# A change to a kernel

A Trainium2 kernel in raw Bass. Each change is traced through the code before it is run; then its result is given, and at the end why.

## The inputs

From the reference program:

~~~python
D_MODEL = 1024
BATCH = 1
SEQ = 512
DEPTH = 2
DEC_BATCH = 8
DEC_SEQ = 8
PAST_LEN = 256
PAGE_SIZE = 128
D_MIX = D_MODEL
D_CONV = D_MIX // 4
N_HEADS = 8
HEAD_DIM = 64
N_KV = 2
GROUP = N_HEADS // N_KV
D_ATT = N_HEADS * HEAD_DIM
D_POOL = D_MIX - D_CONV - D_ATT
N_POOL = 4
POOL_GD = D_POOL // N_POOL
POOL_WINDOWS = (2, 4, 8, 16)
POOL_MAX = 16
CONV_W = 31
L_BLK = 64
TOP_N = 16
WINDOW = 512
Q_BLOCK = 128
DEC_Q_BLOCK = 1
FORCE = 1e4
NEG = -1e30
TINY = 1e-30
ATT_SCALE = HEAD_DIM ** -0.5
D_FF = 2816
N_EXPERTS = 8
TOP_K = 2
D_FF_E = 1408
ALPHA = (2 * DEPTH) ** 0.25
BETA = (8 * DEPTH) ** -0.25
LN_EPS = 1e-5
OFF_GLU = 2 * D_CONV
OFF_Q = OFF_GLU + D_ATT
OFF_KC = OFF_Q + 2 * N_KV * HEAD_DIM
OFF_KS = OFF_KC + 2 * N_KV * HEAD_DIM
OFF_KW = OFF_KS + 2 * N_KV * HEAD_DIM
OFF_GATE = OFF_KW + 3 * N_HEADS
D_IN = OFF_GATE + D_POOL
IN_SPLITS = (OFF_GLU, OFF_Q, OFF_KC, OFF_KS, OFF_KW, OFF_GATE)
kernel_name = 'hymba_conv_nsa_pool_deepnorm_step'
~~~

The reference program's inputs, by name, type and shape:

~~~text
x_prompt: float32 [1, 512, 1024]
x_sample: float32 [8, 8, 1024]
cache_cmp_kv: float32 [2, 20, 128, 2, 2, 64]
cache_slc_kv: float32 [2, 20, 128, 2, 2, 64]
cache_swa_kv: float32 [2, 8, 256, 2, 2, 64]
state_conv: float32 [2, 8, 30, 256]
state_pool: float32 [2, 8, 15, 256]
page_table: int32 [8, 2]
ln_in_g: float32 [1024]
ln_in_b: float32 [1024]
w_in: float32 [2, 1024, 2072]
b_in: float32 [2, 2072]
conv_dw_w: float32 [2, 31, 256]
conv_dw_b: float32 [2, 256]
conv_ln_g: float32 [2, 256]
conv_ln_b: float32 [2, 256]
conv_pw_w: float32 [2, 256, 256]
conv_pw_b: float32 [2, 256]
cmp_pe: float32 [2, 2, 64, 64]
cmp_w: float32 [2, 2, 4096, 64]
pool_w: float32 [2, 4, 64, 64]
pool_scale: float32 [2, 256]
w_out: float32 [2, 1024, 1024]
b_out: float32 [2, 1024]
ln1_g: float32 [2, 1024]
ln1_b: float32 [2, 1024]
ln2_g: float32 [2, 1024]
ln2_b: float32 [2, 1024]
ffn_w_gu: float32 [1, 1024, 5632]
ffn_w_dn: float32 [1, 2816, 1024]
moe_w_router: float32 [1, 1024, 8]
moe_b_router: float32 [1, 8]
moe_w_gu: float32 [1, 8, 1024, 2816]
moe_w_dn: float32 [1, 8, 1408, 1024]
~~~

## The kernel

This version passes the check below. Parts that the changes do not touch are left out, as marked.

~~~python
import concourse.bass as bass
import numpy as np
from concourse import mybir
from contextlib import ExitStack
F32 = mybir.dt.float32
F32R = mybir.dt.float32r
I32 = mybir.dt.int32
ALU = mybir.AluOpType
ACT = mybir.ActivationFunctionType
AX = mybir.AxisListType
P = 128
D = 1024
KD = D // P
SEQ, NB, TB = 512, 8, 8
NS = NB * TB
TOK = SEQ + NS
HALF = TOK // 2
DEPTH = 2
HD, NKV, GRP = 64, 2, 4
NH = NKV * GRP
PAST, PAGE = 256, 128
NPG = PAST // PAGE
LB = 64
NBP, NBS = SEQ // LB, PAST // LB
NBLK = NBP + NB * NBS
CW, PW = 31, 16
# ... lines 27 to 29 left out
DFF, DFE, NE = 2816, 1408, 8
NFC = DFF // 256
NEC = 6
# ... lines 33 to 42 left out
def columns(widths):
    at, out = 0, {}
# ... lines 45 to 48 left out
PAR, NPAR = columns([("bin", 17), ("cw", 2 * CW), ("cb", 2), ("clg", 2), ("clb", 2), ("pwb", 2), ("psc", 2),
# ... lines 50 to 74 left out
def in_order(eng, own):
    counts = {}
    def done(ins, event=own, start=0):
        ins.then_inc(event, 1)
        counts[id(event)] = counts[id(event)] + 1 if id(event) in counts else 1
        eng.wait_ge(event, start + counts[id(event)])
    return done
def program(nc, a):
# ... lines 83 to 85 left out
    with ctx:
        def sb(name, width, rows=P, dt=F32):
            return ctx.enter_context(nc.sbuf_tensor(name, [rows, width], dt))
# ... lines 89 to 91 left out
        H = sb("h", KD * TOK)
        MHI = in_place_of_next("mixed_high", KD * TOK)
        X = sb("x", KD * TOK)
        HHI = in_place_of_next("h_high", KD * TOK)
        YT = sb("yt", KD * TOK)
        WHI = in_place_of_next("w_high", 4096)
        WR = [sb("w0", 4096), sb("w1", 4096)]
        WLO = in_place_of_next("w_low", 4096)
        WR.append(sb("w2", 4096))
# ... lines 101 to 107 stand in the diff
        UE = sb("uext", 2 * (UP + NB * US))
        GLO = in_place_of_next("hidden_low", KD * TOK)
        PA = sb("parena", 5632)
        BIAS = sb("bias", NH * SEQ)
        PAR_ = sb("par", DEPTH * NPAR + 2 * KD)
        CON_ = sb("con", NCON)
        MEAN = sb("mean", P)
        MEANC = sb("meanc", P)
        CCT = sb("cct", 2 * NBLK)
        VC = sb("vc", P, rows=NBLK)
        PC = sb("pc", 2 * NBLK)
        SM = sb("sm", 96)
        BQ = sb("bq", 4 * DEPTH)
        PT = sb("pages", NB * NPG, rows=1, dt=I32)
        SLOT = sb("slot", 10, dt=I32)
        TASK = sb("task", 2 * NT + 1, rows=1, dt=I32)
        PS = ctx.enter_context(nc.psum_tensor("ps", [P, 8, 512], F32))
# ... lines 125 to 129 left out
        conv = X[:, 0:2 * TOK].rearrange("p (c n) -> p c n", c=2)
        sig = X[:, 2 * TOK:4 * TOK].rearrange("p (c n) -> p c n", c=2)
        pooled = sig
        ext = X[:, 4 * TOK:4 * TOK + 2 * EXT].rearrange("p (c n) -> p c n", c=2)
        gT = X[0:24, 4 * TOK + 2 * EXT:5 * TOK + 2 * EXT]
        wgate = X[:, 5 * TOK + 2 * EXT:5 * TOK + 2 * EXT + 192].rearrange("p (k n) -> p k n", k=KD)
        gx = YT[0:24, 4 * EXT + 96:4 * EXT + 96 + NPAIR * P]
        win_a = YT[:, 0:2 * EXT].rearrange("p (c n) -> p c n", c=2)
        win_b = YT[:, 2 * EXT:4 * EXT].rearrange("p (c n) -> p c n", c=2)
# ... lines 139 to 149 stand in the diff
        ptr = PA[:, 4096:5632].rearrange("p (s n) -> p s n", s=3)
        MIXED = (0, 1, 6, 7, 2, 3, 4, 5)
        tiles = lambda t: t[:, :].rearrange("p (k n) -> p k n", k=KD)
        h_parts = tiles(HHI), tiles(HLO)
        mixed_parts = tiles(MHI), tiles(GLO)
        hid_parts = tuple(t[:, 0:4 * TOK].rearrange("p (s k n) -> p s k n", s=2, k=2) for t in (GHI, GLO))
        hid = PA[:, 5 * TOK:6 * TOK]
        piece_raw = [WR[1][:, D * i:D * (i + 1)] for i in range(4)]
        piece_parts = [(WHI[:, D * i:D * (i + 1)], WLO[:, D * i:D * (i + 1)]) for i in range(4)]
        silu = PA[:, 4 * TOK:5 * TOK]
        sq = PA[:, 5 * TOK:7 * TOK].rearrange("p (s n) -> p s n", s=2)
        std = PA[:, 7 * TOK:8 * TOK]
# ... lines 162 to 165 left out
        bias = BIAS[:, :].rearrange("p (h n) -> p h n", h=NH)
        cct = CCT[:, :].rearrange("p (c n) -> p c n", c=2)
# ... lines 168 to 186 left out
        def par(name, l, n=0, rows=P):
            at = l * NPAR + PAR[name] + n
            return PAR_[0:rows, at:at + 1]
        def z_pair(name):
            return 2 * (ZI[name] % 4)
        def pair(name, rows=P):
            b = z_pair(name)
            return PS[0:rows, b:b + 2, 0:HALF]
        def less(s, j, n=1):
            return SM[:, 5 * s + j:5 * s + j + n]
        def total(s, j, n=1):
            return SM[:, 64 + 5 * s + j:64 + 5 * s + j + n]
        def flat(ap):
            return ap.rearrange("p (a n) -> p a n", a=2)
        def pieces(name, rows=slice(0, P)):
            b = z_pair(name)
            return [(PS[rows, b, 0:HALF], 0, HALF), (PS[rows, b + 1, 0:SEQ - HALF], HALF, SEQ),
                    (PS[rows, b + 1, SEQ - HALF:HALF], SEQ, TOK)]
        def ev(name):
            return ctx.enter_context(nc.semaphore(name))
        def freed(name):
            n = ZI[name]
# ... lines 209 to 215 stand in the diff
        z_full = ev("z_full")
        act_own, dve_own, pool_own = (ctx.enter_context(nc.semaphore(n)) for n in ("act_own", "dve_own", "pool_own"))
        consts_in, x_in = (ctx.enter_context(nc.semaphore(n)) for n in ("consts_in", "x_in"))
        states_in, pages_in, mixw_in = (ctx.enter_context(nc.semaphore(n)) for n in ("states_in", "pages_in", "mixw_in"))
        pair_in = [ctx.enter_context(nc.semaphore(f"pair_in{i}")) for i in range(2)]
        pt_in, out_kv, out_state, out_past = (ctx.enter_context(nc.semaphore(n)) for n in ("pt_in", "out_kv", "out_state", "out_past"))
        ones_set, qz_zeroed, zeros_set = ev("ones_set"), ev("qz_zeroed"), ev("zeros_set")
        ln_centered, ln_squared, ln_sq_used, ln_scaled, ln_out = (
            ev(n) for n in ("ln_centered", "ln_squared", "ln_sq_used", "ln_scaled", "ln_out"))
        z_free = {"act": ev("z_free_act"), "dve": ev("z_free_dve"), "lnc": ln_centered}
        conv_done, pooled_ready = (ev(n) for n in ("conv_done", "pooled_ready"))
        s_full, s_read, p_max, p_exp, p_ready, t_full, t_out, av_done, o_out = (
            ev(n) for n in ("s_full", "s_read", "p_max", "p_exp", "p_ready", "t_full", "t_out", "av_done", "o_out"))
        h_scaled, gate_spread = ev("h_scaled"), ev("gate_spread")
        slot_ready, task_ready, route_masks = (ev(n) for n in ("slot_ready", "task_ready", "route_masks"))
        moe_rb, moe_in, xd_zero, scattered = (ctx.enter_context(nc.semaphore(n)) for n in ("moe_rb", "moe_in", "xd_zero", "scattered"))
        x_loaded, y_stored, lnrow_in = (ctx.enter_context(nc.semaphore(n)) for n in ("x_loaded", "y_stored", "lnrow_in"))
        x_turned, xT_ready, e_full, e_silu, e_hid, eT_full, eT_ready, e_down, e_yout = (
            ctx.enter_context(nc.semaphore(n)) for n in ("x_turned", "xT_ready", "e_full", "e_silu", "e_hid", "eT_full",
# ... lines 235 to 237 left out
        y_gathered = [ctx.enter_context(nc.semaphore(f"y_gathered{i}")) for i in range(2)]
        gate_exp, var_ready, dev_ready, stats_ready, normalized, gained, h_alpha = (
            ev(n) for n in ("gate_exp", "var_ready", "dev_ready", "stats_ready", "normalized", "gained", "h_alpha"))
# ... lines 241 to 257 stand in the diff
                pieces_of["o", m, l] = len(piece_read)
                piece_read.append(f"o{m}.{l}")
            for c in range(NFC + 1 if l == 0 else 0):
# ... lines 261 to 289 left out
        def _(sp):
            sp.dma_start(x, a["xt"]).then_inc(x_in, 16)
            sp.dma_start(PAR_[:, :], a["par"]).then_inc(consts_in, 16)
            sp.dma_start(CON_[:, :], a["con"]).then_inc(consts_in, 16)
            sp.dma_start(PT[:, :], a["page_table"]).then_inc(pt_in, 16)
            sp.dma_start(BIAS[:, :], a["bias"]).then_inc(consts_in, 16)
            def load_w(key, src, n=4096):
                c = chunk_of[key]
                if c >= 3:
                    done, count = chunk_read[c - 3]
                    sp.wait_ge(done, count)
                if key == ("glu", 1):
                    sp.wait_ge(z_full, ZI[f"fd{KD - 1}.{NFC - 1}"] + 1)
                sp.dma_start(WR[c % 3][:, 0:n], src).then_inc(w_loaded[c % 3], 16)
# ... lines 304 to 316 left out
            def load_piece(l, p):
                if p >= 4:
                    sp.wait_ge(w_low, p - 3)
                if p == pieces_start[l]:
                    sp.wait_ge(z_full, ZI[f"cmp1.{l}"] + 1)
                sp.dma_start(piece_raw[p % 4], a["split_w"][p]).then_inc(piece_in[p % 4], 16)
            for l in range(DEPTH):
                load_w(("glu", l), a["w_in"][l, 0])
                load_w(("kcks", l), a["w_in"][l, 2])
                load_w(("kwp", l), a["w_in"][l, 1])
# ... lines 327 to 334 left out
                for c in range(2):
                    sp.dma_start(ue[:, c, UP:].rearrange("p (b n) -> p b n", b=NB)[:, :, 0:CW - 1],
                                 a["state_conv"][l, :, c]).then_inc(states_in, 16)
# ... lines 338 to 356 stand in the diff
                    load_piece(l, p)
                load_pair(l, 1)
                load_pair(l, 2)
# ... lines 360 to 366 stand in the diff
            sp.dma_start(MC[:, MCON["rb"]:MCON["rb"] + NE], a["rb_row"].broadcast_to([P, NE])).then_inc(moe_rb, 16)
            sp.wait_ge(z_full, ZI["o7.1"] + 1)
            for i in range(2):
                sp.dma_start(lnrow[:, i, :], a["ln_rows"][i:i + 1, :].broadcast_to([P, D])).then_inc(lnrow_in, 16)
            sp.wait_ge(z_full, ZI["o7.1"] + 1)
            def load_up(e, c, t):
                k = NWC + c
                slot = WR[k % 3]
                wide = 4096 if c < NEC - 1 else 2048
                at = slice(0, 1) if t is None else bass.ds(e, 1)
                src = a["moe_gu"][at, c] if c < NEC - 1 else a["moe_gu_last"][at]
                if t is not None:
                    sp.wait_ge(e_full, t * NEC + (c + 1))
                sp.dma_start(slot[:, 0:wide], src.rearrange("a p n -> (a p) n")).then_inc(w_loaded[k % 3], 16)
# ... lines 381 to 385 left out
            with sp.Fori(0, T) as t:
                e = sp.value_load(TASK[0:1, bass.ds(t, 1)], min_val=0, max_val=NE - 1)
                e_next = sp.value_load(TASK[0:1, bass.ds(t + 1, 1)], min_val=0, max_val=NE - 1)
                for c in range(NEC):
# ... lines 390 to 397 left out
                    sp.dma_start(CA[:, (k % 2) * 2048:(k % 2) * 2048 + kk * D],
                                 src.rearrange("a p n -> (a p) n")).then_inc(d_loaded[k % 2], 16)
            for t in range(5):
                r = P if t < 4 else NS
                sp.wait_ge(fin_ready, t + 1)
                sp.dma_start(a["out_y"][t * P:t * P + r, :], xf[0:r, t % 2, :]).then_inc(out_y[t % 2], 16)
# ... lines 404 to 410 stand in the diff
            done = in_order(pool, pool_own)
            done(nc.gpsimd.memset(MEAN[:, :], 1.0 / D))
            done(nc.gpsimd.memset(MEANC[:, :], 1.0 / (2 * P)), ones_set)
            done(nc.gpsimd.memset(ue[:, :, 0:CW - 1], 0.0))
            done(nc.gpsimd.memset(SM[:, :], 0.0))
            done(nc.gpsimd.memset(QA[:, :], 0.0), qz_zeroed)
            pool.wait_ge(consts_in, 48)
            for l in range(DEPTH):
                pool.wait_ge(states_in, 16 * 5 * (l + 1))
                for c in range(2):
                    pool.wait_ge(z_free["dve"], freed(f"a{c}.{l}"))
                    pool.dma_start(a["out_conv_p"][l, c], ue[:, c, SEQ:UP]).then_inc(out_state, 16)
                    pool.dma_start(a["out_conv_s"][l, c],
                                   ue[:, c, UP:].rearrange("p (b n) -> p b n", b=NB)[:, :, TB:US]).then_inc(out_state, 16)
                    pool.wait_ge(z_free["act"], freed(f"p{c}.{l}"))
                    pool.dma_start(a["out_pool_p"][l, c], ext[:, c, SEQ:EP]).then_inc(out_state, 16)
# ... lines 427 to 431 left out
            pool.wait_ge(av_done, T_L * DEPTH)
# ... lines 433 to 436 left out
            for t in range(5):
                r = P if t < 4 else NS
                pool.wait_ge(z_free["act"], freed(f"ht{t}"))
# ... lines 440 to 476 left out
        def _(act):
# ... lines 478 to 480 left out
            def free_z(ins):
                done(ins, z_free["act"])
# ... lines 483 to 501 left out
            def norm(lm, lv, src, dst, K, gname, bname, l, func):
                squares(lm, src, K, sq)
                deviation(lv, std)
                affine(lm, src, dst, K, gname, bname, l, func)
            eps = SM[:, 42:43]
            act.wait_ge(qz_zeroed, 1)
            done(nc.scalar.activation(eps, SM[:, 41:42], ACT.Copy, bias=EPS))
            act.wait_ge(consts_in, 48)
            norm("lm", "lv", x, h, KD, None, None, 0, ACT.Identity)
            for l in range(DEPTH):
                for c in range(2):
                    wait_z(f"g{c}.{l}")
                    free_z(nc.scalar.activation(flat(sig[:, c, :]), pair(f"g{c}.{l}"), ACT.Sigmoid, bias=par("bin", l, c)))
                for c, name in enumerate(("ck", "cv")):
                    wait_z(f"{name}.{l}")
# ... lines 517 to 529 stand in the diff
                    act.dma_start(a["out_kv"][l, 2 + n], kvz[:, 2 + n, :]).then_inc(out_kv, 16)
                for n, name in enumerate(("wk", "wv")):
# ... lines 532 to 537 stand in the diff
                        if hi <= SEQ:
                            done(nc.scalar.activation(ext[:, c, PW - 1 + lo:PW - 1 + hi], ps, ACT.Identity, bias=par("bin", l, 6 + c)))
                        else:
                            free_z(nc.scalar.activation(
                                ext[:, c, EP:].rearrange("p (b n) -> p b n", b=NB)[:, :, PW - 1:],
                                ps.rearrange("p (b n) -> p b n", b=NB), ACT.Identity, bias=par("bin", l, 6 + c)))
                wait_z(f"gate.{l}")
                free_z(nc.scalar.activation(flat(gT), pair(f"gate.{l}", 24), ACT.Sigmoid, bias=par("bin", l, 16, 24)))
                for a_ in range(NPAIR):
                    src = gT[:, SEQ + 2 * TB * a_:SEQ + 2 * TB * (a_ + 1)].rearrange("p (b n) -> p b n", b=2)
                    ins = nc.scalar.activation(gx[:, a_ * P:(a_ + 1) * P].rearrange("p (b h n) -> p b h n", b=2, h=NH),
                                               src.unsqueeze(2).to_broadcast([24, 2, NH, TB]), ACT.Copy)
# ... lines 550 to 568 left out
                def split_high(l, p):
                    if p < pieces_start[l] + 4:
                        wait_z(f"cmp1.{l}")
# ... lines 572 to 578 left out
                def turned(copies):
# ... lines 580 to 583 left out
                    for i, (dst, src) in enumerate(copies(n)):
                        ins = nc.scalar.activation(dst, src, ACT.Copy)
# ... lines 586 to 590 left out
                def exps(u, kind):
                    act.wait_ge(p_max, l * U_L + u + 1)
                    s, pc = u % 4, pcmp[u // 2 % 2]
                    if kind == "prompt":
# ... lines 595 to 597 left out
                        for j in range(GRP):
                            ins = nc.scalar.activation(pr[s][:, j, 0:(i + 1) * P], pr[s][:, j, 0:(i + 1) * P], ACT.Exp,
                                                       bias=less(s, j), accum_out=total(s, j))
# ... lines 601 to 604 left out
                    else:
                        if kind == 0:
                            done(nc.scalar.activation(pc[:, 0:NBLK], pc[:, 0:NBLK], ACT.Exp, bias=less(s, 4), accum_out=total(s, 4)))
                        done(nc.scalar.activation(pr[s][:, 0, 0:PAST + NS], pr[s][:, 0, 0:PAST + NS], ACT.Exp,
                                                  bias=less(s, 0), accum_out=total(s, 0)), p_exp)
# ... lines 610 to 638 left out
                if l == 0:
                    for c in range(NFC + 1):
                        for m in range(2 if c < NFC else 0):
                            wait_z(f"fg{m}.{c}")
                            if 2 * c + m >= 1:
                                act.wait_ge(z_free["dve"], freed(f"fu{1 - m}.{c - 1 + m}"))
# ... lines 645 to 697 left out
        def _(dve):
# ... lines 699 to 702 left out
            def free_z(ins):
                done(ins, z_free["dve"])
# ... lines 705 to 708 left out
            def scale(lv, src, K, std_):
                dve.wait_ge(z_free["act"], freed(lv))
# ... lines 711 to 721 left out
            for l in range(DEPTH):
                if l == 1:
                    dve.wait_ge(out_state, 16 * 8)
                for c in range(2):
                    dve.wait_ge(z_free["act"], freed(f"g{c}.{l}"))
# ... lines 727 to 729 left out
                            done(V.scalar_tensor_tensor(out=ue[:, c, CW - 1 + lo:CW - 1 + hi], in0=ps, scalar=par("bin", l, 2 + c),
                                                             in1=sig[:, c, lo:hi], op0=ALU.add, op1=ALU.mult))
# ... lines 732 to 736 left out
                for c in range(2):
# ... lines 738 to 740 left out
                        done(V.tensor_scalar(out_, src(0), par("cw", l, c * CW), par("cb", l, c), ALU.mult, ALU.add))
                    for k in range(1, CW):
                        for i, (out_, src) in enumerate(views):
                            ins = V.scalar_tensor_tensor(out=out_, in0=src(k), scalar=par("cw", l, c * CW + k), in1=out_,
# ... lines 745 to 749 left out
                dve.wait_ge(z_free["act"], freed(f"p1.{l}"))
# ... lines 751 to 769 left out
                def queries(j):
# ... lines 771 to 773 left out
                    for g in range(NKV):
                        rows = slice(HD * g, HD * g + HD)
                        b = PAR_[rows, l * NPAR + PAR["bin"] + 12 + j:l * NPAR + PAR["bin"] + 13 + j]
                        for ps, lo, hi in pieces(name, rows):
                            if hi <= SEQ:
                                done(V.tensor_scalar(qz[rows, g, j, lo:hi], ps, b, HD ** -0.5, ALU.add, ALU.mult))
                            else:
                                for b2 in range(2):
                                    at = b2 * HD + g * 32 + j * TB
                                    ins = V.tensor_scalar(qs[rows, :, b2, at:at + TB],
                                                          ps.rearrange("p (a b n) -> p a b n", a=NPAIR, b=2)[:, :, b2, :],
                                                          b, HD ** -0.5, ALU.add, ALU.mult)
                                    (free_z if g == 1 and b2 == 1 else done)(ins)
# ... lines 787 to 794 stand in the diff
                center(f"cm.{l}", conv, 2)
                queries(2)
                queries(3)
# ... lines 798 to 800 left out
                gs = SM[:, 48:60].rearrange("p (a w) -> p a w", a=NPAIR)
                gsel = YT[:, 4 * EXT:4 * EXT + 96].rearrange("p (a h w) -> p a h w", a=NPAIR, h=NH)
                hmask = CON_[:, CON["hmask"]:CON["hmask"] + NH]
                done(V.tensor_tensor(gsel.rearrange("p a h w -> p a w h"),
                                          PS[:, z_pair(f"gs.{l}"), 0:96].rearrange("p (a h w) -> p a w h", a=NPAIR, h=NH),
# ... lines 806 to 812 stand in the diff
                    entry[0] += 1
                    return PS[:, e % 4, :]
                mx = SM[:, 44:48]
# ... lines 816 to 854 left out
                def split_low(l, p):
                    if p < pieces_end[l]:
                        dve.wait_ge(w_high, p + 1)
                        hi, lo = piece_parts[p % 4]
# ... lines 859 to 864 left out
                def ready(u):
                    s, pc = u % 4, pcmp[u // 2 % 2]
                    dve.wait_ge(p_exp, l * U_L + u + 1)
                    if u < NU:
# ... lines 869 to 877 left out
                        for j in range(GRP):
                            ins = V.tensor_scalar(pr[s][:, j, 0:n], pr[s][:, j, 0:n], rc[:, j:j + 1], None, ALU.mult)
# ... lines 880 to 890 left out
                def out(u):
# ... lines 892 to 898 left out
                    else:
                        a_ = (u - NU) // 2
                        for g in range(NKV):
                            rows = slice(HD * g, HD * g + HD)
                            ins = V.tensor_copy(
# ... lines 904 to 931 left out
                if l == 0:
# ... lines 933 to 938 left out
                    for c in range(NFC + 1):
                        if c < NFC:
                            for m in range(2):
                                dve.wait_ge(z_free["act"], freed(f"fg{m}.{c}"))
# ... lines 943 to 1076 left out
        def _(pe):
            M = nc.tensor.matmul
            def take(name):
                n = ZI[name]
                if n >= 4:
                    prev, owner = sched[n - 4]
                    pe.wait_ge(z_free[owner], freed(prev))
                return z_pair(name)
            def full(ins):
                ins.then_inc(z_full, 1)
            def halves():
                return [(0, slice(0, HALF)), (1, slice(HALF, TOK))]
            def product(name, steps, rows=P, normed=None):
                b = take(name)
                for i, (w, act_) in enumerate(steps):
                    if normed is not None:
                        pe.wait_ge(ln_out, normed + i + 1)
                    for n, cols in halves():
                        last = M(PS[0:rows, b + n, 0:HALF], w, act_[:, cols], start=(i == 0), stop=(i == len(steps) - 1))
# ... lines 1096 to 1098 left out
            def variances(lm, lv, K, mean, sq_):
                before = ln_before[lm][1]
                b = take(lv)
                for k in range(K):
                    pe.wait_ge(ln_squared, before + k + 1)
                    for n, cols in halves():
                        last = M(PS[:, b + n, 0:HALF], mean[:, :], sq_[:, k % 2, cols], start=(k == 0), stop=(k == K - 1))
                    if k < K - 1:
                        last.then_inc(ln_sq_used, 1)
# ... lines 1108 to 1111 left out
            def weights(key):
                c = chunk_of[key]
                pe.wait_ge(w_loaded[c % 3], 16 * (c // 3 + 1))
                return WR[c % 3][:, :].rearrange("p (k n) -> p k n", k=KD)
# ... lines 1116 to 1118 left out
            for l in range(DEPTH):
                def project(key, names, normed=None):
                    w = weights((key, l))
                    for name in names:
                        i = TILES[key].index(name)
# ... lines 1124 to 1139 stand in the diff
                project("kwp", TILES["kwp"])
# ... lines 1141 to 1147 stand in the diff
                means(f"cm.{l}", conv, 2, MEANC)
                project("q", ("q2", "q3"))
                variances(f"cm.{l}", f"cvar.{l}", 2, MEANC, csq)
                pe.wait_ge(z_free["act"], freed(f"gate.{l}"))
                for t in range(5):
                    r = P if t < 4 else NS
# ... lines 1154 to 1164 left out
                pe.wait_ge(z_free["dve"], freed(f"cmp1.{l}"))
# ... lines 1166 to 1168 left out
                for a_ in range(NPAIR):
                    last = nc.tensor.transpose(PS[:, b, 24 * a_:24 * a_ + 24], gx[:, a_ * P:(a_ + 1) * P], ident[0:24, 0:24])
# ... lines 1171 to 1174 left out
                pe.wait_ge(z_free["act"], freed(f"pw1.{l}"))
                pe.wait_ge(z_free["dve"], freed(f"gs.{l}"))
# ... lines 1177 to 1183 left out
                def scores(u, e):
                    if u < NU:
                        i, g, w = units[u]
                        cols = slice(i * P, (i + 1) * P)
                        if w == 0 and e == 0:
                            ps = score_bank()
                            for j in range(GRP):
                                last = M(ps[:, NBP * j:NBP * (j + 1)], qz[:, g, j, cols], cct[:, 0, 0:NBP], start=True, stop=True)
                            last.then_inc(s_full, 1)
# ... lines 1193 to 1197 left out
                    else:
                        a_, w = divmod(u - NU, 2)
                        if w == 0 and e == 0:
                            pe.wait_ge(pair_in[a_ % 2], 16 * 5 * (l * 2 + a_ // 2 + 1))
                            ps = score_bank()
                            for b2 in range(2):
                                last = M(ps[:, 0:NBLK], qs[:, a_, b2, :], cct[:, 0, :], start=(b2 == 0), stop=(b2 == 1))
                            last.then_inc(s_full, 1)
# ... lines 1206 to 1210 left out
                        for b2 in range(2):
                            last = M(ps[:, PAST:PAST + NS], qs[:, a_, b2, :], kvz[:, 2 - 2 * w, SEQ:TOK], start=(b2 == 0), stop=(b2 == 1))
                        last.then_inc(s_full, 1)
                def turn(u, part):
# ... lines 1215 to 1218 left out
                    if u < NU:
                        for j in range(GRP):
                            if part < 0:
                                last = nc.tensor.transpose(ps[0:NBP, j * P:(j + 1) * P], pc[:, NBP * j:NBP * (j + 1)], ident)
                            else:
                                last = nc.tensor.transpose(ps[:, j * P:(j + 1) * P], pr[s][:, j, part * P:(part + 1) * P], ident)
                    else:
# ... lines 1226 to 1229 left out
                        last = nc.tensor.transpose(ps[0:NS, 256:384], pr[s][:, 0, 2 * P:2 * P + NS], ident)
                    last.then_inc(t_full, 1)
                    tile[0] += 1
                def add_values(u, part, n, o):
                    pe.wait_ge(t_out, n + 1)
                    ps, p_ = PS[:, 6 + o % 2, :], ptr[:, n % 3, :]
                    if u < NU:
                        i, g, w = units[u]
                        if part < 0:
                            last = M(ps, VC[0:NBP, :], p_[0:NBP, :], start=True, stop=False)
                        else:
                            last = M(ps, vg[:, part, w * P:(w + 1) * P], p_, start=False, stop=(w == 1 and part == i))
                    else:
# ... lines 1243 to 1251 left out
                        last = M(out, vg[0:NS, 4, w * P:(w + 1) * P], p_[0:NS, 256:384], start=False, stop=(w == 1), skip_group_check=True)
                    last.then_inc(av_done, 1)
# ... lines 1254 to 1293 left out
                pe.wait_ge(z_free["dve"], freed(f"o{KD - 1}.{l}"))
                norm(f"lm1.{l}", f"lv1.{l}", h, KD, MEAN)
                if l == 0:
# ... lines 1297 to 1308 left out
                    pe.wait_ge(z_free["dve"], freed(f"fd{KD - 1}.{NFC - 1}"))
# ... lines 1310 to 1319 left out
            pe.wait_ge(z_free["act"], freed("rl"))
# ... lines 1321 to 1335 left out
            for j in range(5):
                last = M(PS[:, b, 40:48], ones, masks[:, j, :], start=(j == 0), stop=(j == 4))
# ... lines 1338 to 1340 left out
            pe.wait_ge(z_free["dve"], freed("rk"))
            pe.wait_ge(z_free["act"], freed("ht4"))
# ... lines 1343 to 1346 left out
            def turn_rows():
                for k in range(KD):
                    last = nc.tensor.transpose(PS[:, k // 4, (k % 4) * P:(k % 4 + 1) * P], xg[:, 0, k * P:(k + 1) * P], ident)
                last.then_inc(x_turned, 1)
            pe.wait_ge(x_loaded, 16)
            turn_rows()
            with pe.Fori(0, T) as t:
                pe.wait_ge(xT_ready, t + 1)
                def up(c):
                    k_ = NWC + c
                    n = 512 if c < NEC - 1 else 256
                    pe.wait_ge(w_loaded[k_ % 3], t * (16 * NEC // 3) + 16 * (k_ // 3 + 1))
                    w = WR[k_ % 3][:, 0:KD * n].rearrange("p (k n) -> p k n", k=KD)
                    for k in range(KD):
                        last = M(PS[:, 2 + c % 2, 0:n], xgT[:, k, :], w[:, k, :], start=(k == 0), stop=(k == KD - 1))
                    last.then_inc(e_full, 1)
                def turn_hidden(c):
                    pe.wait_ge(e_hid, t * NEC + (c + 1))
                    for k in range(2 if c < NEC - 1 else 1):
                        last = nc.tensor.transpose(PS[:, 4 + c % 2, k * P:(k + 1) * P], ehid[:, c % 2, k * P:(k + 1) * P], ident)
                    last.then_inc(eT_full, 1)
                def down(c):
# ... lines 1369 to 1373 left out
                    for k in range(2 if c < NEC - 1 else 1):
                        for n in range(2):
                            at = (k_ % 2) * 2048 + k * D + n * 512
                            last = M(PS[:, 6 + n, :], ehT[:, c % 2, k, :], CA[:, at:at + 512], start=(c == 0 and k == 0), stop=(c == NEC - 1))
                    last.then_inc(e_down, 1)
# ... lines 1379 to 1394 left out
def constants():
# ... lines 1396 to 1399 left out
    bias = -slope[None, :, None] * dist[:, None, :]
    bias = np.where(dist[:, None, :] < 0, -1e30, bias)
# ... lines 1402 to 1436 left out
    return bias.astype(f), con.astype(f), mcon[:, 0:MCON["rb"]].astype(f)
def layout(v):
    out = {}
    tok = np.concatenate([v["x_prompt"].reshape(SEQ, D), v["x_sample"].reshape(NS, D)])
    rows = lambda w: np.ascontiguousarray(w.reshape(-1, P, w.shape[-1]).transpose(1, 0, 2))
    out["xt"] = rows(np.ascontiguousarray(tok.T))
    heads = [512 + HD * hh + np.arange(HD) for j in range(GRP) for hh in (j, j + GRP)]
    order = {"glu": np.r_[256:512, 0:256], "kwp": np.r_[1536:1792, 1816:2072], "kcks": np.r_[1024:1536], "q": np.concatenate(heads)}
# ... lines 1445 to 1455 stand in the diff
    gu, dn = v["ffn_w_gu"][0], v["ffn_w_dn"][0]
    two = lambda w, f, c, n: np.concatenate([w[:, 256 * c + P * i:256 * c + P * (i + 1)] if s == 0 else w[:, f + 256 * c + P * i:f + 256 * c + P * (i + 1)]
                                             for i in range(n) for s in range(2)], 1)
    ups = [rows(two(gu, DFF, c, 2)).reshape(P, KD, 4, P).transpose(2, 0, 1, 3).reshape(4, P, D) for c in range(NFC)]
    downs = [rows(dn[256 * c:256 * (c + 1)]).transpose(1, 0, 2) for c in range(NFC)]
    ffn = np.concatenate([part for c in range(NFC + 1) for part in (ups[c:c + 1] + (downs[c - 1:c] if c else []))])
    out["split_w"] = np.concatenate([outs[0], ffn, outs[1]])
    mg, md = v["moe_w_gu"][0], v["moe_w_dn"][0]
    gate_up = lambda w, c, n: np.concatenate([w[:, 256 * c:256 * c + n], w[:, DFE + 256 * c:DFE + 256 * c + n]], 1)
    out["moe_gu"] = np.stack([np.stack([rows(gate_up(w, c, 256)).reshape(P, -1) for c in range(NEC - 1)]) for w in mg])
    out["moe_gu_last"] = np.stack([rows(gate_up(w, NEC - 1, P)).reshape(P, -1) for w in mg])
    out["moe_dn"] = np.stack([np.stack([rows(w[256 * c:256 * (c + 1)]).reshape(P, -1) for c in range(NEC - 1)]) for w in md])
    out["moe_dn_last"] = np.stack([rows(w[256 * (NEC - 1):]).reshape(P, -1) for w in md])
    out["w_router"] = rows(v["moe_w_router"][0])
# ... lines 1470 to 1483 stand in the diff
    for g in range(2):
        pw[:, :, g, :, g, :] = v["pool_w"].reshape(DEPTH, 2, 2, HD, HD)[:, :, g]
    out["pool_w"] = np.ascontiguousarray(pw.reshape(DEPTH, 2, P, P).transpose(0, 2, 1, 3))
    out["pw_w"] = np.stack([rows(w) for w in v["conv_pw_w"]])
    col = lambda a: a.reshape(-1, P).T
    parts = []
    for l in range(DEPTH):
        b = v["b_in"][l]
        bg = np.zeros((P, 1), np.float32)
        bg[0:24, 0] = b[gate]
        parts += [col(b[np.concatenate([order[n] for n in ("glu", "kwp", "kcks", "q")])]), bg,
# ... lines 1495 to 1510 left out
    for n, shape in _OUTS.items():
# ... lines 1512 to 1515 left out
    rows = kv.reshape(DEPTH, 3, 2, NKV, HD, TOK).transpose(1, 0, 5, 2, 3, 4)
# ... lines 1517 to 1524 left out
~~~

## The check

Each version is built for the chip and then run in the instruction-level simulator with its race detector on. The run must end, and the outputs must be finite and agree with the reference within bounds. A version can fail by a data race, a semaphore race, a deadlock, NaN or inf, wrong values, a read of memory that it has not written, or a refusal by the build. The simulator fills memory that was never written with NaN and refuses most reads of bytes that still belong to an earlier tile.

## Change 1, to the kernel above

~~~diff
--- before.py
+++ after.py
@@ -101,7 +101,6 @@
         HLO = in_place_of_next("h_low", KD * TOK)
         QA = sb("qarena", 5 * D)
         KVZ = sb("kvz", 4 * TOK)
-        KCS = sb("kcs", 2 * NS)
         GHI = in_place_of_next("hidden_high", 4 * TOK)
         CA = sb("carena", 4096)
         VG = sb("vtok", 5 * 280)
@@ -139,11 +138,11 @@
         qz = QA[:, 0:NKV * GRP * SEQ].rearrange("p (g j n) -> p g j n", g=NKV, j=GRP)
         qs = QA[:, NKV * GRP * SEQ:].rearrange("p (a b r) -> p a b r", a=NPAIR, b=2)
         kvz = KVZ[:, :].rearrange("p (k n) -> p k n", k=4)
-        kcs = KCS[:, :].rearrange("p (c n) -> p c n", c=2)
+        kc_rows = CA[:, 0:2 * TOK].rearrange("p (c n) -> p c n", c=2)
         cpair = CA[:, :].rearrange("p (s w b g n) -> p s w b g n", s=2, w=2, b=2, g=NPG)
         vg = VG[:, :].rearrange("p (t n) -> p t n", t=5)
         ue = UE[:, :].rearrange("p (c n) -> p c n", c=2)
-        cmpt = PA[:, 0:2 * (NBLK + 1) * LB].rearrange("p (c n l) -> p c n l", c=2, l=LB)
+        cmpt = PA[:, 0:2 * (NBLK + 1) * LB].rearrange("p (c b g l) -> p c b g l", c=2, g=NKV, l=LB // 2)
         pr = [ap.rearrange("p (j n) -> p j n", j=GRP)
               for ap in (PA[:, 0:2048], PA[:, 2048:4096], X[:, 4 * TOK:4 * TOK + 2048], X[:, 0:2048])]
         pcmp = [PC[:, NBLK * i:NBLK * (i + 1)] for i in range(2)]
@@ -209,7 +208,7 @@
             return ln_done(name) if sched[n][1] == "lnc" else sum(o == sched[n][1] for _, o in sched[:n + 1])
         w_loaded = [ctx.enter_context(nc.semaphore(f"w_loaded{i}")) for i in range(3)]
         d_loaded = [ctx.enter_context(nc.semaphore(f"d_loaded{i}")) for i in range(2)]
-        half_read = ev("half_read")
+        kc_spread = ev("kc_spread")
         piece_in = [ctx.enter_context(nc.semaphore(f"piece_in{i}")) for i in range(4)]
         mixed_high, mixed_low = ev("mixed_high_ready"), ev("mixed_low_ready")
         w_high, w_low, h_low, hid_low = (ev(n) for n in ("w_high_ready", "w_low_ready", "h_low_ready", "hid_low_ready"))
@@ -241,17 +240,14 @@
         fin_ready, out_y = ev("fin_ready"), [ctx.enter_context(nc.semaphore(f"out_y{i}")) for i in range(2)]
         chunk_of = {}
         for l in range(DEPTH):
-            for n in ["glu", "kcks", "kwp", "cmp0", "cmp1", "q", "cmp2", "cmp3"]:
+            for n in ["glu", "kcks", "kwp", "cmp", "q"]:
                 chunk_of[n, l] = len(chunk_of)
         NWC = len(chunk_of)
-        last_read = {("glu", "a1"), ("kwp", "p1"), ("kcks", "sv"), ("q", "q3"), ("cmp1", "cmp0"), ("cmp3", "cmp1"),
-                     }
+        last_read = {("glu", "a1"), ("kwp", "p1"), ("kcks", "sv"), ("q", "q3"), ("cmp", "cmp1")}
         chunk_read = {}
         for l in range(DEPTH):
             for n, z in last_read:
                 chunk_read[chunk_of[n, l]] = z_full, ZI[f"{z}.{l}"] + 1
-            for i, n in enumerate(("cmp0", "cmp2")):
-                chunk_read[chunk_of[n, l]] = half_read, 2 * l + i + 1
         pieces_of, piece_read, pieces_end = {}, [], []
         for l in range(DEPTH):
             for m in range(KD):
@@ -338,19 +334,17 @@
                 for b in range(NB):
                     for g in range(NPG):
                         at = NBP + b * NBS + g * (PAGE // LB)
-                        sp.dma_start(cmpt[:, :, at:at + PAGE // LB, :],
+                        sp.dma_start(cmpt[:, :, at:at + PAGE // LB],
                                      a["cmp_pages"][l, bass.ds(page[b * NPG + g], 1)].rearrange("a p c n -> (a p) c n")
                                      ).then_inc(pages_in, 16)
-                sp.dma_start(cmpt[:, :, NBLK, :], a["pe"][l]).then_inc(pages_in, 16)
-                load_w(("cmp0", l), a["cmp_w"][l, 0])
-                load_w(("cmp1", l), a["cmp_w"][l, 1])
+                sp.dma_start(cmpt[:, :, NBLK], a["pe"][l]).then_inc(pages_in, 16)
+                load_w(("cmp", l), a["cmp_w"][l])
                 if l == 1:
                     sp.wait_ge(z_full, ZI[f"fd{KD - 1}.{NFC - 1}"] + 1)
                 sp.dma_start(poolw, a["pool_w"][l]).then_inc(mixw_in, 16)
                 sp.dma_start(pww, a["pw_w"][l]).then_inc(mixw_in, 16)
                 load_w(("q", l), a["w_in"][l, 3])
-                load_w(("cmp2", l), a["cmp_w"][l, 2])
-                load_w(("cmp3", l), a["cmp_w"][l, 3])
+                sp.wait_ge(out_kv, 16 * 6 * (l + 1))
                 load_pair(l, 0)
                 sp.dma_start(a["out_past"][l], a["swa_cache"][l, :, TB:PAST, :]).then_inc(out_past, 16)
                 for p in range(pieces_start[l], pieces_start[l] + 4):
@@ -360,7 +354,7 @@
                 load_pair(l, 3)
                 for p in range(pieces_start[l] + 4, pieces_end[l]):
                     load_piece(l, p)
-            sp.wait_ge(out_kv, 16 * 16)
+            sp.wait_ge(out_kv, 16 * 12)
             sp.wait_ge(av_done, T_L * DEPTH)
             sp.dma_start(MC[:, 0:MCON["rb"]], a["mcon"]).then_inc(moe_in, 16)
             sp.dma_start(wrt, a["w_router"]).then_inc(moe_in, 16)
@@ -404,7 +398,7 @@
             sp.wait_ge(out_y[0], 16 * 3)
             sp.wait_ge(out_y[1], 16 * 2)
             sp.wait_ge(out_past, 16 * DEPTH)
-            sp.wait_ge(out_kv, 16 * 16)
+            sp.wait_ge(out_kv, 16 * 12)
             sp.wait_ge(out_state, 16 * 16)
         @block.gpsimd
         def _(pool):
@@ -517,13 +511,9 @@
                     if c == 0:
                         act.wait_ge(ln_out, ln_done("lm" if l == 0 else "lm2"))
                         if l == 1:
-                            act.wait_ge(out_kv, 16 * 8)
-                    for ps, lo, hi in pieces(f"{name}.{l}"):
-                        dst = PA[:, c * (NBLK + 1) * LB + lo:c * (NBLK + 1) * LB + hi] if hi <= SEQ else kcs[:, c, :]
-                        ins = nc.scalar.activation(dst, ps, ACT.Identity, bias=par("bin", l, 8 + c))
-                        (done if hi <= SEQ else free_z)(ins)
-                    act.dma_start(a["out_kv"][l, c, :, 0:SEQ], PA[:, c * (NBLK + 1) * LB:c * (NBLK + 1) * LB + SEQ]).then_inc(out_kv, 16)
-                    act.dma_start(a["out_kv"][l, c, :, SEQ:TOK], kcs[:, c, :]).then_inc(out_kv, 16)
+                            act.wait_ge(out_kv, 16 * 6)
+                    free_z(nc.scalar.activation(flat(kc_rows[:, c, :]), pair(f"{name}.{l}"), ACT.Identity, bias=par("bin", l, 8 + c)))
+                    act.dma_start(a["out_kv"][l, c], kc_rows[:, c, :]).then_inc(out_kv, 16)
                 for n, name in enumerate(("sk", "sv")):
                     wait_z(f"{name}.{l}")
                     free_z(nc.scalar.activation(flat(kvz[:, 2 + n, :]), pair(f"{name}.{l}"), ACT.Identity, bias=par("bin", l, 10 + n)))
@@ -532,6 +522,11 @@
                     wait_z(f"{name}.{l}")
                     free_z(nc.scalar.activation(flat(kvz[:, n, :]), pair(f"{name}.{l}"), ACT.Identity, bias=par("bin", l, 4 + n)))
                     act.dma_start(a["out_kv"][l, 4 + n], kvz[:, n, :]).then_inc(out_kv, 16)
+                for c in range(2):
+                    for g in range(NKV):
+                        rows = kc_rows[HD * g:HD * (g + 1), c, 0:SEQ].rearrange("p (b l o) -> p b l o", b=NBP, o=2)
+                        for o in range(2):
+                            done(nc.scalar.activation(cmpt[HD * o:HD * (o + 1), c, 0:NBP, g, :], rows[:, :, :, o], ACT.Copy), kc_spread)
                 for c in range(2):
                     wait_z(f"p{c}.{l}")
                     for ps, lo, hi in pieces(f"p{c}.{l}"):
@@ -787,8 +782,10 @@
                 def blocks(c):
                     wait_z(f"cmp{c}.{l}")
                     bk = z_pair(f"cmp{c}.{l}")
-                    done(V.tensor_copy(SM[:, 40:41], PS[:, bk, NBLK:NBLK + 1]))
-                    free_z(V.tensor_scalar(cct[:, c, :], PS[:, bk, 0:NBLK], SM[:, 40:41], None, ALU.add))
+                    ps = PS[0:HD, bk, 0:2 * (NBLK + 1)].rearrange("p (b g) -> p b g", g=NKV)
+                    done(V.tensor_copy(SM[0:HD, 40:41], ps[:, NBLK, 0:1]))
+                    done(V.tensor_scalar(cct[0:HD, c, :], ps[:, 0:NBLK, 0], SM[0:HD, 40:41], None, ALU.add))
+                    free_z(V.tensor_scalar(cct[HD:P, c, :], ps[:, 0:NBLK, 1], SM[0:HD, 40:41], None, ALU.add))
                 blocks(0)
                 queries(0)
                 queries(1)
@@ -806,7 +803,6 @@
                                           hmask.unsqueeze(1).unsqueeze(1).to_broadcast([P, NPAIR, 3, NH]), ALU.mult))
                 free_z(V.tensor_reduce(gs, gsel.rearrange("p a h w -> p a w h"), AX.X, ALU.add))
                 entry, group = [l * S_L], [0]
-                dve.wait_ge(out_kv, 16 * 8 * (l + 1))
                 def score():
                     e = entry[0]
                     dve.wait_ge(s_full, e + 1)
@@ -1124,16 +1120,13 @@
                         product(f"{name}.{l}", [(w[:, k, i * P:(i + 1) * P], h[:, k, :]) for k in range(KD)],
                                 normed=normed if i == 0 else None)
                 def compress(c):
+                    ch = chunk_of["cmp", l]
+                    pe.wait_ge(w_loaded[ch % 3], 16 * (ch // 3 + 1))
+                    w = WR[ch % 3][:, :].rearrange("p (c l e) -> p c l e", c=2, e=HD)
                     b = take(f"cmp{c}.{l}")
-                    for n in range(2):
-                        ch = chunk_of[f"cmp{2 * c + n}", l]
-                        pe.wait_ge(w_loaded[ch % 3], 16 * (ch // 3 + 1))
-                        w = WR[ch % 3][:, :].rearrange("p (l n) -> p l n", n=P)
-                        for i in range(LB // 2):
-                            at = n * (LB // 2) + i
-                            last = M(PS[:, b, 0:NBLK + 1], w[:, i, :], cmpt[:, c, :, at], start=(at == 0), stop=(at == LB - 1))
-                        if n == 0:
-                            last.then_inc(half_read, 1)
+                    for i in range(LB // 2):
+                        last = M(PS[0:HD, b, 0:2 * (NBLK + 1)], w[:, c, i, :], cmpt[:, c, :, :, i].rearrange("p b g -> p (b g)"),
+                                 start=(i == 0), stop=(i == LB // 2 - 1))
                     full(last)
                 project("glu", TILES["glu"], normed=ln_before["lm" if l == 0 else "lm2"][1])
                 project("kcks", TILES["kcks"])
@@ -1141,7 +1134,7 @@
                 pe.wait_ge(states_in, 16 * 5 * (l + 1))
                 product(f"gate.{l}", [(wgate[:, k, :], h[:, k, :]) for k in range(KD)], rows=24)
                 pe.wait_ge(pages_in, 16 * (NB * NPG + 1) * (l + 1))
-                pe.wait_ge(z_free["act"], freed(f"cv.{l}"))
+                pe.wait_ge(kc_spread, 8 * (l + 1))
                 compress(0)
                 project("q", ("q0", "q1"))
                 pe.wait_ge(conv_done, 2 * (l + 1))
@@ -1445,11 +1438,8 @@
     gate = np.r_[1792:1816]
     out["w_in"] = np.stack([np.stack([rows(w[:, order[n]]).reshape(P, -1) for n in ("glu", "kwp", "kcks", "q")]) for w in v["w_in"]])
     out["w_gate"] = np.stack([rows(w[:, gate]) for w in v["w_in"]])
-    cw = v["cmp_w"].reshape(DEPTH, 2, LB, HD, HD)
-    bd = np.zeros((DEPTH, 2, NKV, HD, LB, NKV, HD), np.float32)
-    for g in range(NKV):
-        bd[:, :, g, :, :, g, :] = cw.transpose(0, 1, 3, 2, 4)
-    out["cmp_w"] = np.ascontiguousarray(bd.reshape(DEPTH, 2, P, 2, LB // 2, P).transpose(0, 1, 3, 2, 4, 5)).reshape(DEPTH, 4, P, 4096)
+    cw = v["cmp_w"].reshape(DEPTH, 2, LB // 2, 2, HD, HD)
+    out["cmp_w"] = np.ascontiguousarray(cw.transpose(0, 3, 4, 1, 2, 5)).reshape(DEPTH, P, 4096)
     att = np.concatenate([256 + HD * hh + np.arange(HD) for j in range(GRP) for hh in (j, j + GRP)])
     mixed = np.concatenate([np.arange(256), att, np.arange(768, D)])
     outs = [rows(w[mixed]).reshape(P, KD, KD, P).transpose(2, 0, 1, 3).reshape(KD, P, D) for w in v["w_out"]]
@@ -1470,14 +1460,16 @@
     kt = lambda kv, c: kv[..., :, c, :, :].reshape(*kv.shape[:-4], PAGE, P)
     sw = lambda a: np.swapaxes(a, -1, -2)
     cmp_ = v["cache_cmp_kv"]
-    out["cmp_pages"] = np.ascontiguousarray(np.stack([sw(kt(cmp_, 0)), sw(kt(cmp_, 1))], 3))
+    n_phys = cmp_.shape[1]
+    odd = cmp_.reshape(DEPTH, n_phys, PAGE // LB, LB // 2, 2, 2, NKV, HD)
+    out["cmp_pages"] = np.ascontiguousarray(odd.transpose(0, 1, 4, 7, 5, 2, 6, 3)).reshape(DEPTH, n_phys, P, 2, -1)
     slc = v["cache_slc_kv"]
     out["slc_pages"] = np.ascontiguousarray(np.concatenate([sw(kt(slc, 0)), kt(slc, 1)], -1))
     swa = v["cache_swa_kv"].reshape(DEPTH, NPAIR, 2, NPG, PAGE, 2, NKV, HD)
     out["swa_pairs"] = np.ascontiguousarray(np.concatenate([sw(kt(swa, 0)), kt(swa, 1)], -1).transpose(0, 1, 4, 2, 3, 5))
     out["swa_cache"] = v["cache_swa_kv"].reshape(DEPTH, NB, PAST, 2 * P)
-    pe = v["cmp_pe"].transpose(0, 3, 1, 2)
-    out["pe"] = np.ascontiguousarray(np.concatenate([pe, pe], 1))
+    pe = v["cmp_pe"].reshape(DEPTH, 2, LB // 2, 2, HD).transpose(0, 3, 4, 1, 2).reshape(DEPTH, P, 2, 1, LB // 2)
+    out["pe"] = np.ascontiguousarray(np.broadcast_to(pe, (DEPTH, P, 2, NKV, LB // 2)))
     chan = lambda s: np.ascontiguousarray(s.reshape(DEPTH, NB, s.shape[2], 2, P).transpose(0, 4, 3, 1, 2))
     out["state_conv"], out["state_pool"] = chan(v["state_conv"]), chan(v["state_pool"])
     pw = np.zeros((DEPTH, 2, 2, HD, 2, HD), np.float32)
~~~

### Trace

1. The diff, hunk by hunk.
 - Buffers: `KCS` goes. `kc_rows` becomes a view of `CA[:, 0:2*TOK]` (2*576 = 1152 columns). `cmpt` becomes (c, b, g, l) with l = 32.
 - Semaphores: `half_read` goes and `kc_spread` arrives.
 - Chunk table: the weights per layer fall from eight chunks to five.
 - SP: page and `pe` loads use the new view. There is one `cmp` load, and a new `out_kv` wait of 96*(l+1) precedes `load_pair(l, 0)`. The end waits become 16*12.
 - ACT: ck/cv are written whole to `kc_rows` and stored by one DMA each. After wk/wv, eight copies spread `kc_rows` into `cmpt`.
 - DVE: `blocks` reads 64 PSUM rows. The `out_kv` wait before the scores goes.
 - PE: `compress` does 32 matmuls over 82 columns, and its wait moves to `kc_spread`.
 - Host: the layouts of `cmp_w`, `cmp_pages` and `pe` change.

2. Does the new `cmpt` fit? NBLK = 8 + 8*4 = 40, so 2*41*64 = 5248 columns give b = 41, inside PA's 5632. A page destination is [128, 2, 2, 2, 32] against a source of [128, 2, 128]. Both hold 256 elements per partition in the same order. The old destination [128, 2, 2, 64] already met that source shape, so its rank difference was accepted too.

3. Do the values agree? Token 2l+o of a block goes to partition 64*o + channel, column l. The spread uses `(b l o)` with o = 2 and writes rows `HD*o:HD*(o+1)`. The pages transpose to (o, hd, c, block, g, l), the weights to (o, hd, c, l, e), and `pe` to (o, hd, c, g, l). All agree. `compress` sums 32 steps over 128 partitions, which covers 64 tokens by halves. The b and g steps are 64 and 32 with g = 2, so they merge into one step of 32. Column 2b+g matches `rearrange("p (b g) -> p b g")`. The `pe` value is the same for both g, so reading g = 0 is enough.

4. Are the operands legal? The matmul output is 64 rows by 82 fp32, within one bank. `cct[HD:P]` is written from PSUM rows 0:64, with the scalar in `SM[0:HD]`. The starts are 0 and 64. Each instruction has one PSUM tensor input, which the PSUM rules allow. `SM` was zeroed in full and column 40 is rewritten first.

5. Do the chunk slots still rotate safely? In layer 0 the chunks are glu 0, kcks 1, kwp 2, cmp 3 and q 4. So q lands in `WR[1]`, the bytes of `piece_raw`. Ahead of layer 0's first piece, `load_piece` waits only for `cmp1`. Could q3 still be reading? `project("q", ("q2", "q3"))` stands before the unprinted span 1154 to 1164. `compress(0)` is the only call printed earlier, so `compress(1)` must come after q3, and the Trainium skill on TensorE states that matmuls complete in program order. For layer 1, q is chunk 9 in slot 0, with the same order. MoE starts at NWC = 10, where 10 % 3 = 1 as 16 % 3 was. Slot 1 has had chunks 1, 4 and 7, so its count of 16*(10//3 + 1) = 64 is the fourth load.

6. Do the semaphores add up? `out_kv` gains six DMAs of 16 per layer: 96, then 192. ACT's layer 1 wait of 96 keeps the layers apart. `kc_spread` gains 2*2*2 = 8 per layer, and PE waits for 8*(l+1). ACT reaches the spread after wv, which PE makes in `project("kwp")` before its wait. SP's `out_kv` wait comes after the weights that kwp needs have been issued. No cycle appears.

7. Which order went away with DVE's `out_kv` wait? It kept `pr` writes in PA away from the old stores out of PA. Those stores now leave `CA`, and `pr` does not cover `CA`. The PE reads of `cmpt` end with `cmp1`, which DVE consumes in `blocks`.

8. The new tenant of `CA`: who else writes it? `cpair` divides its 4096 columns into two slots of 2048, so slot 0 is columns 0:2048 and contains all of `kc_rows`. `load_pair(l, 0)` fills slot 0. The readers of `kc_rows` are the two store DMAs and the eight ACT copies. In layer 1, ACT's writes come after `ln_out` for `lm2`, which lies behind layer 0's attention and FFN, so the earlier contents are finished.

9. Are both readers finished before `load_pair(l, 0)`? SP's new line is `sp.wait_ge(out_kv, 16 * 6 * (l + 1))`. The six increments are from ck, cv, sk, sv, wk and wv. ACT issues the wv store with `act.dma_start(a["out_kv"][l, 4 + n], ...)`, and only then enters the loop with `ACT.Copy` from `rows` and `kc_spread`. A DMA is asynchronous, so `out_kv` = 96 states that six stores landed; it says nothing of copies issued later on ACT. The stores are covered and the spread is not.

10. Does another SP wait imply the spread? `load_w(("cmp", 0))` waits for chunk 0's read (`a1`). `load_w(("q", 0))`, chunk 4, waits for chunk 1, which is `z_full` for `sv`. Neither follows the spread. The pool-weight wait exists only for l = 1 and concerns layer 0's FFN. `kc_spread` is waited on only by PE and by ACT itself through `done`. The piece wait for `cmp1`, which would imply it, comes after `load_pair(l, 0)`. The body of `load_pair` is left out, but it did not change, so it cannot name the new semaphore; before the change nothing in layer 0 had used slot 0 of `CA` before it.

11. Can they meet in time? Each copy covers 256 elements; at 224 + 256 cycles it takes about 0.4 µs, so eight take over 3 µs. The wv store takes about 2 µs from its issue. SP can therefore issue the pair's DMAs while ACT still reads `kc_rows` columns 0:512 and 576:1088. Nothing orders that DMA write with those reads.

12. Weighing. Layout, counts, slots and operand rules close. The remaining fault is the unordered DMA write into `cpair` slot 0 against ACT's spread reads of `kc_rows`, present in both layers. A race detector should report it before any wrong value is compared. The doubt left is an unprinted wait inside `load_pair`. The forecast is a data race.

Verdict before the run: it fails with a data race (chance of passing: 14 in 100).

### Result

The version failed with a data race.

~~~text
RaceCondition: Single-core race (core 0)
WRITE(carena) without proper synchronization with prior op READ(carena) which is Activation instruction #33, but this WRITE is only synchronized with Activation instructions through #31. The current op is SDMA packets on HWDGE queue of SP (qSPDynamicHW) engines 0,1,2,3,4,5,6,7,8,9,10,11,12,13,14,15 (#34 on engine 0).
Prior Instruction I-1092 : ACT Activation out=[dt.float32@parena_set:[[5632, 64], [64, 8], [1, 32]]] in=[dt.float32@carena_set:[[4096, 64], [2, 256]], 0, 1, 0] func=ActivationFunctionType.Copy  update:S[kc_spread]++1
Current Instruction I-299 :  SP DMACopy wait:S[out_kv]>=96 out=[dt.float32@carena_set:[[4096, 128], [1, 256]], R64[SP_bcreg0_lo:SP_bcreg0_hi]] in=[dt.float32@in_slc_pages_set:R[SP_tmp_213][[256, 128], [1, 256]], R64[SP_bcreg0_lo:SP_bcreg0_hi]] queue=qSPDynamicHW mode=Copy oob_is_err=True cce_op=AluOpType.bypass single_packet=False ant_dge_precooked=True  update:S[pair_in0]+=16
~~~

## Trying a fix

Steps 9 and 10 found this fault: the write is `load_pair(0, 0)` behind `out_kv` >= 96, the unfinished read an `ACT.Copy` spread instruction, #33, against ACT order known only through #31. SP needs all eight `kc_spread` increments per layer; the stores' wait must stay beside it.

~~~diff
--- before.py
+++ after.py
@@ -346,4 +346,5 @@
                 load_w(("q", l), a["w_in"][l, 3])
                 sp.wait_ge(out_kv, 16 * 6 * (l + 1))
+                sp.wait_ge(kc_spread, 8 * (l + 1))
                 load_pair(l, 0)
                 sp.dma_start(a["out_past"][l], a["swa_cache"][l, :, TB:PAST, :]).then_inc(out_past, 16)
~~~

With both waits, slot 0 is refilled only after the stores and all eight copies per layer; layer 1 reaches 16. The spread needs only wk, wv and earlier work, whose weights SP has already issued, so no cycle should form. Later increments come from ACT after the counted ones, so the semaphore use is ordered. The remaining risk is a second fault the early stop hid, in unprinted aliases of `CA`, `PA` or the weight slots, or in values. Chance of passing: 86 in 100.

The patched version passed the check.

The run confirms that one more wait on SP clears the message and that no second fault shows in the check; the patched version was not run on a chip. It cures the fault. It gives up the overlap of the spread with the slot 0 load and the `out_past` store; the piece loads behind them wait for `cmp1`, which follows the spread in any case. Moving the spread loop ahead of the wk/wv loop would let `out_kv` cover the copies, since ACT waits for each through `done`; no run tested that.

## Why change 1 failed

A wait covers only work ordered before the increments it counts. This follows from the code: the last store that `out_kv` counts is issued ahead of the spread, while each `kc_spread` increment hangs on a copy and fires at its completion. Before the change, `load_pair(l, 0)` needed no such guard, because the ck and cv rows lay in `PA` and `KCS`, not in `CA`.

A chip is exposed too: the Trainium skill's architecture page says engines run in parallel and meet only through semaphores. An early load would replace prompt rows not yet spread. Not run there.

The trace in hindsight. Step 9 decided it, by noting that ACT issues the wv store "and only then enters the loop with `ACT.Copy`"; step 10 then excluded the other SP waits.

The counts of steps 2, 5 and 6 hold when redone: 2*41*64 = 5248, 10 % 3 = 16 % 3 = 1, a fourth load at 64, and 8 increments per layer.

Step 5 places the left-out call `compress(1)` by exclusion, and step 10's view of `load_pair` rested on a left-out body. The message settles the latter for layer 0: the load carries only the `out_kv` wait, and no earlier wait covered the copy. Step 12's claim for layer 1 follows from the printed lines except for left-out lines on SP's path, the body of `load_pair` among them, and the failing run stopped in layer 0; the patched version waits in both layers.

To carry over. When data moves into a buffer that a later DMA refills, list every reader of the new tenant and check that the waits ahead of the refill cover each of them, by its own increment or by one ordered after it. A count of store completions does not cover engine reads issued after the last store.
